# A change to a kernel

A Trainium2 kernel in Tile. Each change is traced through the code before it is run; then its result is given, and at the end why.

## The inputs

From the reference program:

~~~python
D_MODEL = 1024
BATCH = 1
SEQ = 256
DEPTH = 1
DEC_BATCH = 1
DEC_SEQ = 1024
PAST_LEN = 512
GRID_W = 64
HEAD_DIM = 64
MIX_WIDTH = D_MODEL
GROUP_WIDTH = MIX_WIDTH // 4
H_SWA = GROUP_WIDTH // HEAD_DIM
KV_SWA = H_SWA // 2
WINDOW = 128
BLOCK = 128
H_GQA = GROUP_WIDTH // HEAD_DIM
KV_GQA = H_GQA // 2
HY_CH = GROUP_WIDTH
HY_ORDER = 2
HY_BANDS = 16
HY_EMB = 2 * HY_BANDS + 1
HY_FH = 64
HY_TARGET = 1e-2
HY_FAST = 0.3
HY_SLOW = 1.5
H_GLA = 4
DV_GLA = GROUP_WIDTH // H_GLA
DK_GLA = DV_GLA // 2
GLA_RANK = 16
GLA_CHUNK = 64
GLA_NORM = 16.0
D_FF = 2816
N_MOD = 9
ROPE_THETA = 10000.0
EPS = 1e-6
IN_SIZES = (H_SWA * HEAD_DIM, KV_SWA * HEAD_DIM, KV_SWA * HEAD_DIM,
            3 * HY_CH,
            H_GQA * HEAD_DIM, KV_GQA * HEAD_DIM, KV_GQA * HEAD_DIM,
            H_GLA * DK_GLA, H_GLA * DK_GLA, H_GLA * DV_GLA, 2 * GLA_RANK, H_GLA * DV_GLA)
IN_WIDTH = sum(IN_SIZES)
kernel_name = 'hymba_style_diffusion_prefix_step'
~~~

The reference program's inputs, by name, type and shape:

~~~text
x_prompt: float32 [1, 256, 1024]
x_sample: float32 [1, 1024, 1024]
cache_swa_k: float32 [1, 1, 512, 2, 64]
cache_swa_v: float32 [1, 1, 512, 2, 64]
cache_gqa_k: float32 [1, 1, 512, 2, 64]
cache_gqa_v: float32 [1, 1, 512, 2, 64]
state_gla: float32 [1, 1, 2, 4, 32, 64]
c: float32 [1, 1024]
c_ctx: float32 [1024]
w_mod: float32 [1, 1024, 9216]
b_mod: float32 [1, 9216]
norm_g: float32 [1, 3, 1024]
ffn_w_in: float32 [1, 2, 1024, 5632]
ffn_w_out: float32 [1, 2, 2816, 1024]
w_in: float32 [1, 1024, 2592]
w_out: float32 [1, 1024, 1024]
mix_g: float32 [1, 1024]
swa_sink: float32 [1, 4]
qk_norm_g: float32 [1, 2, 64]
hy_conv_w: float32 [1, 3, 768]
hy_conv_b: float32 [1, 768]
hy_w1: float32 [1, 33, 64]
hy_b1: float32 [1, 64]
hy_w2: float32 [1, 64, 64]
hy_b2: float32 [1, 64]
hy_w3: float32 [1, 64, 1024]
hy_freq: float32 [1, 2, 64]
hy_bias: float32 [1, 2, 256]
gla_gate_w: float32 [1, 2, 16, 128]
gla_gate_b: float32 [1, 2, 128]
final_g: float32 [1024]
~~~

## The kernel

This version passes the check below. Parts that the changes do not touch are left out, as marked.

~~~python
from contextlib import ExitStack
import concourse.bass as bass
import concourse.tile as tile
from concourse import mybir
import copy
F32 = mybir.dt.float32
F32R = mybir.dt.float32r
ACTF = mybir.ActivationFunctionType
ALU = mybir.AluOpType
AX = mybir.AxisListType
PSUM = bass.MemoryType.PSUM
DRAM = bass.MemoryType.DRAM
T_LAT, T_CTX, T_ALL = 1024, 256, 1280
CHUNKS = [(0, 512), (512, 512), (1024, 256)]
EPS = 1e-6
class Env:
    def __init__(self, tc):
        self.tc = tc
        self.nc = tc.nc
        self.seq = 0
    def set_banks(self, stack, alias=(), keep=False, side=None, **banks):
        self.banks = dict(self.banks) if keep else {}
        for n, b in banks.items():
            self.banks[n] = stack.enter_context(self.tc.tile_pool(name="ps" + n, bufs=b, space=PSUM, side=side))
        for n, other in alias:
            self.banks[n] = self.banks[other]
    def with_banks(self, stack, **kw):
        other = copy.copy(self)
        other.set_banks(stack, **kw)
        return other
    def psum(self, name="a"):
        return self.banks[name].tile([128, 512], F32, tag="ps", name="ps")
    def load(self, out, in_):
        if out.dtype == F32R:
            out = out.bitcast(F32)
        if in_.dtype == F32R:
            in_ = in_.bitcast(F32)
        return self.nc.sync.dma_start(out=out, in_=in_)
def split_hi_lo(E, src, hi, lo, hi_engine="act", lo_engine="pool"):
    nc = E.nc
    if hi_engine == "act":
        nc.scalar.activation(out=hi, in_=src, func=ACTF.Copy)
    elif hi_engine == "dve":
        nc.vector.tensor_copy(hi, src)
    else:
        nc.gpsimd.tensor_copy(hi, src)
    eng = nc.gpsimd if lo_engine == "pool" else nc.vector
    low = eng.tensor_tensor(out=lo, in0=src, in1=hi.bitcast(F32), op=ALU.subtract)
    if lo_engine == "dve":
        E.last_low = low.ins
def rsqrt_into(E, pool, out, ssum, scale, n, width=512, tags=("rs_v", "rs_r", "rs_t"), tiles=None,
# ... lines 52 to 54 left out
    if tiles is None:
        tiles = [pool.tile([128, width], F32, tag=tag, name="rs") for tag in tags]
# ... lines 57 to 65 left out
R_HALF = 0.7071067811865476
MAGIC = 12582912.0
INV_2PI = 0.15915494309189535
C1, C2, C3 = 6.28125, 0.00193500518798828125, 3.01991598e-07
PI_F = 3.1415925
def dft_consts(np):
    out = {}
    for nm, J in (("lat", 8), ("ctx", 2)):
# ... lines 74 to 81 left out
        L = 128 * J
# ... lines 83 to 91 left out
def swp(a):
    return a[:, ::-1]
def fft(E, pool, J, W, stage1, dst, halves=None):
# ... lines 95 to 99 left out
    if halves is None:
        a = pool.tile([128, 2, 4, W], F32, tag="fa", name="fa")
        b = pool.tile([128, 2, 4, W], F32, tag="fb", name="fb")
# ... lines 103 to 108 left out
    def pair(f_re, f_im):
        step = f_im - f_re + J
        flat = dst.rearrange("p r j w -> p (r j) w")
        return flat[:, f_re:f_re + step + 1:step]
    g = nc.gpsimd
    c = pool.tile([128, 2, 2, W], F32, tag="fc", name="fc")
    d = pool.tile([128, 2, 2, W], F32, tag="fd", name="fd")
# ... lines 116 to 122 left out
    A, B, P, M = (pool.tile([128, 2, W], F32, tag=f"f{n}", name=f"f{n}") for n in "ABPM")
# ... lines 124 to 127 left out
    e = pool.tile([128, 2, W], F32, tag="fe", name="fe")
    f = pool.tile([128, 2, W], F32, tag="ff", name="ff")
# ... lines 130 to 134 left out
def fft_from_dft(E, pool, J, W, banks, dst):
    nc = E.nc
    if J == 2:
        keep = pool.tile([128, 2, W], F32, tag="fk", name="fk")
        nc.scalar.activation(out=keep, in_=banks[1], func=ACTF.Copy)
        def stage1(lo, n, op, out):
            nc.vector.tensor_tensor(out=out.rearrange("p r j w -> p (r j) w"), in0=banks[0], in1=keep, op=op)
    else:
        keep = {}
        for q in (2, 3):
            k = pool.tile([128, 2, 2, W], F32, tag=("fc", "fd")[q - 2], name="fk")
            nc.scalar.activation(out=k, in_=banks[q], func=ACTF.Copy)
            keep[q] = k
        def stage1(lo, n, op, out):
            q = lo // 2
            nc.vector.tensor_tensor(out=out.rearrange("p r j w -> p j r w"), in0=banks[q], in1=keep[q + 2], op=op)
    fft(E, pool, J, W, stage1, dst)
def fft_from_sbuf(E, pool, J, W, src, dst):
    nc = E.nc
    def stage1(lo, n, op, out):
        h = J // 2
        nc.vector.tensor_tensor(out=out, in0=src[:, :, lo:lo + n], in1=src[:, :, lo + h:lo + h + n], op=op)
    fft(E, pool, J, W, stage1, dst)
def alloc_banks(E, J, W):
    if J == 2:
        return [E.psum("h").rearrange("p (r w) -> p r w", r=2) for _ in range(2)]
    return [E.psum("h").rearrange("p (j r w) -> p j r w", j=2, r=2) for _ in range(4)]
def bank_at(banks, J, j, r):
    return banks[j][:, r] if J == 2 else banks[j // 2][:, j % 2, r]
def forward_dft(E, pool, J, W, load_mats, u, dst):
    nc = E.nc
    banks = alloc_banks(E, J, W)
    for j in range(J):
        m = load_mats(0, j)
        for r in range(2):
            nc.tensor.matmul(bank_at(banks, J, j, r), lhsT=m[:, r], rhs=u[:, j], start=True, stop=True)
    fft_from_dft(E, pool, J, W, banks, dst)
def hyena_mlp(E, pool, zsrc, L, w1, w2, cols, h2):
    nc = E.nc
    for c0 in range(0, L, 512):
        n = min(512, L - c0)
        h = pool.tile([64, 512], F32, tag="mz", name="mz")[:33, :n]
        E.load(h, zsrc[:, c0:c0 + n])
        for layer, w in ((0, w1), (1, w2)):
            ps = E.psum("s")[:64, :n]
            nc.tensor.matmul(ps, lhsT=w, rhs=h, start=True, stop=True)
            arg = pool.tile([64, 512], F32, tag="ma", name="ma")[:, :n]
            k = pool.tile([64, 512], F32, tag="mk", name="mk")[:, :n]
# ... lines 183 to 189 left out
            out = h2[:, c0:c0 + n] if layer else pool.tile([64, 512], F32, tag="mz", name="mh")[:, :n]
# ... lines 191 to 193 left out
def hyena_taps(E, pool, J, h2, w3, dec, hdst):
    nc = E.nc
    wv = w3.rearrange("k (d o c) -> k d o c", d=2, o=2)
    for j in range(J):
        dj = pool.tile([128, 256], F32, tag="dj", name="dj")
        E.load(dj, dec[:, j])
        for o in range(2):
            ps = E.psum("s").rearrange("p (d c) -> p d c", d=2)
            nc.tensor.matmul(ps, lhsT=h2[:, j::J], rhs=wv[:, :, o], start=True, stop=True)
            t = pool.tile([128, 2, 256], F32, tag="ht", name="ht")
# ... lines 204 to 208 left out
def hyena_spectra(E, pool, mats, J, W, SW, hsrc, dft, kdst):
    nc = E.nc
    h = J // 2
    for o in range(2):
        for g in range(256 // W):
            gs = slice(g * W, g * W + W)
            sums = [pool.tile([128, 2, h, W], F32, tag=t, name=t) for t in ("sa", "sd")]
            for lo in range(0, h, 2):
                n = min(2, h - lo)
                banks = [E.psum("h").rearrange("p (j r w) -> p j r w", r=2, w=W) for _ in range(2)]
                for q in range(2):
                    for jl in range(n):
                        j = h * q + lo + jl
                        jj = (J - j) % J
                        m0 = mats.tile([128, 2, 128], F32, tag="m0", name="m0")
                        m1 = mats.tile([128, 2, 128], F32, tag="m1", name="m1")
                        hj = mats.tile([128, 2, W], F32, tag="hj", name="hj")
# ... lines 226 to 238 left out
            for s0 in range(0, W, SW):
# ... lines 240 to 244 left out
                ks = pool.tile([128, 2, J, SW], F32, tag="ks", name="ks")
# ... lines 246 to 248 left out
def hyena_conv3(E, raw, cw, cb, out, n):
    nc = E.nc
    nc.vector.tensor_scalar(out=out, in0=raw[:, 1:n + 1], scalar1=cw[:, 1:2], scalar2=cb,
                            op0=ALU.mult, op1=ALU.add)
    nc.vector.scalar_tensor_tensor(out=out, in0=raw[:, 0:n], scalar=cw[:, 0:1], in1=out, op0=ALU.mult, op1=ALU.add)
    nc.vector.scalar_tensor_tensor(out=out, in0=raw[:, 2:n + 2], scalar=cw[:, 2:3], in1=out, op0=ALU.mult, op1=ALU.add)
def hyena(E, P, seq, zrows, cw, cb, bias, dft, kspec, mixg, y_out):
    nc = E.nc
    J = 8 if seq == "lat" else 2
    T = 128 * J
    W = 128 if seq == "lat" else 256
    G = 256 // W
    pool = P["hy"]
    def load_mats(s, j):
        m = P["hym"].tile([128, 2, 128], F32, tag="m", name="m")
        E.load(m, dft[s, j, :, 0:2])
        return m
    def token_major(part, g, tag):
        dst = pool.tile([128, J, W], F32, tag=tag, name="tm")
        for half in range(W // 128):
            m = 2 * part + (g if G == 2 else half)
            z = P["hyz"].tile([128, T], F32, tag="z", name="z")
            for c0 in range(0, T, 512):
                n = min(512, T - c0)
                raw = P["hyr"].tile([128, min(T, 512) + 2], F32, tag="raw", name="raw")[:, :n + 2]
# ... lines 274 to 287 left out
    ytm = pool.tile([128, J, 256], F32, tag="ytm", name="ytm")
    for g in range(G):
        u = token_major(0, g, "u")
        for o in range(2):
            X = pool.tile([128, 2, J, W], F32, tag="X", name="X")
            K = pool.tile([128, 2, J, W], F32, tag="K", name="K")
# ... lines 294 to 297 left out
            t1 = pool.tile([128, J, W], F32, tag="fa", name="t1")
            t2 = pool.tile([128, J, W], F32, tag="fb", name="t2")
# ... lines 300 to 306 left out
            Z = K
# ... lines 308 to 321 left out
    ss = pool.tile([128, 8], F32, tag="ss", name="ss")[:, :J]
    for j in range(J):
        sq = pool.tile([128, 256], F32, tag="fe", name="sq")
        nc.scalar.activation(out=sq, in_=ytm[:, j], func=ACTF.Square, accum_out=ss[:, j:j + 1])
    r = pool.tile([128, 8], F32, tag="r", name="r")[:, :J]
    rsqrt_into(E, P["hy"], r, ss, 1.0 / 256, J, width=8)
    for half in range(2):
        yf = P["hyz"].tile([128, T], F32, tag="z", name="yf")
# ... lines 330 to 340 left out
def gla_consts(np):
    j = np.arange(128)[:, None]
    i = np.arange(128)[None, :]
    same = (j // 64) == (i // 64)
    m = np.stack([same & (j <= i), same & (j >= i)]).astype(np.float32)
    blk = np.tile(np.kron(np.eye(2), np.ones((32, 64))), (2, 1)).astype(np.float32)
    rst = np.ones((128, 512), np.float32)
    rst[:, ::64] = 0
    return {"gmask": np.tile(m[:, :, None], (1, 1, 2, 1)).transpose(1, 0, 2, 3), "gblk": blk, "grst": rst}
def gla_prepare(E, P, seq, zq, zk, zg, gw, gb, grst):
    nc = E.nc
    T = T_LAT if seq == "lat" else T_CTX
# ... lines 353 to 355 left out
    def full(tag, p=tmp):
        return p.tile([128, T], F32, tag=tag + seq, name=tag)
    def t512(tag):
        return tmp.tile([128, 512], F32, tag=tag, name=tag)
# ... lines 360 to 362 left out
    for z in range(2):
# ... lines 364 to 380 left out
        dec = keep.tile([128, nch], F32, tag=f"dec{z}{seq}", name="dec")
# ... lines 382 to 399 left out
def gla(E, P, seq, pre, zv, zr, s0, gcol, y_out, s_out=None):
    nc = E.nc
    T = T_LAT if seq == "lat" else T_CTX
# ... lines 403 to 405 left out
    def full(tag):
        return late.tile([128, T_LAT], F32, tag=tag, name=tag)[:, :T]
    def t512(tag):
        return tmp.tile([128, 512], F32, tag=tag, name=tag)
    v = late.tile([128, 8, 256], F32, tag="v", name="v")[:, :nt]
# ... lines 411 to 413 left out
    def states(z, dec, ke):
        S = late.tile([128, 17, 128], F32, tag="S", name="S")
# ... lines 416 to 444 left out
    def outputs(z, qt, kt, S):
        for t0 in range(0, nt, 2):
            m = 2
            A = []
# ... lines 449 to 475 left out
    def gates():
        out = []
        for p in range(2):
            rd, sg = (tmp.tile([128, T], F32, tag=t + seq, name=t) for t in ("gb"[p], "qk"[p]))
            E.load(rd, zr[p])
            nc.scalar.activation(out=sg, in_=rd, func=ACTF.Exp, scale=-1.0)
            nc.scalar.activation(out=sg, in_=sg, func=ACTF.Ln, bias=1.0)
            nc.scalar.activation(out=sg, in_=sg, func=ACTF.Exp, scale=-1.0)
            nc.gpsimd.tensor_tensor(out=rd, in0=rd, in1=sg, op=ALU.mult)
            out.append(rd)
        return out
    dec0, qt0, kt0, ke0 = pre[0]
    S = states(0, dec0, ke0)
# ... lines 489 to 493 left out
    S = states(1, dec1, ke1)
# ... lines 495 to 497 left out
    spare = [keep.tile([128, T], F32, tag=t + seq, name="spare") for t in ("qt0", "kt0", "ke0", "ke1")]
# ... lines 499 to 513 left out
def attn_prep(E, pool, one, kind, raw, sw, gcols, scale, rope, dst, raw_dst=None):
    nc = E.nc
    n = raw.shape[1]
    def parts(dt=F32):
        return pool.tile([128, 2, 512], dt, tag="hl", name="hl")[:, :, :n]
    if kind == "c":
        R = one.tile([128, 512], F32, tag="R", name="R")[:, :n]
# ... lines 521 to 546 left out
    def __init__(self, kind, seq, qsp, ksp, zv, cache_v, gmix, y_dst):
        self.kind, self.seq, self.qsp, self.ksp = kind, seq, qsp, ksp
        self.zv, self.cache_v, self.gmix, self.y_dst = zv, cache_v, gmix, y_dst
        self.T = T_LAT if seq == "lat" else T_CTX
        self.nk = self.T + (512 if seq == "lat" else 0)
        self.nkt, self.nqt = self.nk // 128, self.T // 128
        self.cw = min(512, self.T)
        self.band = kind == "a" and seq == "lat"
        self.sink = kind == "a"
        self.y = {}
def attn_heads(E, P, g, pr, sink, st):
# ... lines 558 to 560 left out
    k1 = P["kt"].tile([128, nk], F32R, tag="k1", name="k1")
    k2 = P["kt"].tile([128, nk], F32R, tag="k2", name="k2")[:66]
    E.load(k1, g.ksp[128 * pr:128 * pr + 128])
    V = P["kt"].tile([128, g.nkt, 64], F32, tag="v", name="V")
    q1 = P["q"].tile([128, 2, T], F32R, tag="q1", name="q1")
    q2 = P["q"].tile([128, 2, T], F32R, tag="q2", name="q2")
# ... lines 567 to 577 left out
    mx = P["m"].tile([128, 16, 3], F32, tag="mx", name="mx")[:, :2 * nqt, :nblk]
# ... lines 579 to 595 left out
    mm = P["m"].tile([128, 16], F32, tag="mm", name="mm")[:, :n]
# ... lines 597 to 603 left out
    mt, mh, ml, et = (P["m"].tile([16, 128], dt, tag=tag, name=tag)[:n]
# ... lines 605 to 614 left out
def attn_core(E, P, g, pr, st, on_dve):
# ... lines 616 to 618 left out
    for c in range(g.T // cw):
        t0 = c * cw
        acc = [P["acc"].tile([128, cw], F32, tag="acc", name="acc") for _ in range(2)]
        O = E.psum("o")[:, :cw]
# ... lines 623 to 633 left out
        def values(j, kt, s, p, exp):
            for hh in range(2):
                mm = nc.tensor.matmul(O[64 * hh:64 * hh + 64, s], lhsT=V[:, kt], rhs=p[hh], start=j == 0, stop=j == last)
                if hh == 0:
                    E.tc.add_manual_dep(mm.ins, exp.ins.name, mybir.DependencyInfo(
                        mybir.DependencyClass.Sync, mybir.DependencyReason.DATA), reason="both heads")
        def sums(j, s, p):
            for hh in range(2):
                if j == 0:
                    continue
                E.nsum += on_dve
                eng = nc.vector if E.nsum >= 1 else nc.gpsimd
                E.nsum -= E.nsum >= 1
                eng.tensor_tensor(out=acc[hh][:, s], in0=first[hh] if j == 1 else acc[hh][:, s], in1=p[hh], op=ALU.add)
        for j, (kt, a, b) in enumerate(tiles):
# ... lines 649 to 653 left out
            for hh in range(2):
# ... lines 655 to 660 left out
                p.append(P["p"].tile([128, cw], F32, tag="p", name="p")[:, :n])
# ... lines 662 to 675 left out
        y = P["y"].tile([128, cw], F32, tag="y", name="y")
# ... lines 677 to 680 left out
        r = P["tmp"].tile([128, cw], F32, tag="rc", name="r")
        t = P["tmp"].tile([128, cw], F32, tag="rt", name="t")
# ... lines 683 to 689 left out
        if pr == 1:
            ps = E.psum("s")[:, :cw]
            for p in range(2):
                sq = P["tmp"].tile([128, cw], F32, tag="rt", name="sq")
                nc.scalar.activation(out=sq, in_=g.y[p, c], func=ACTF.Square)
                nc.tensor.matmul(ps, lhsT=E.ones128, rhs=sq, start=p == 0, stop=p == 1)
            R = P["tmp"].tile([128, cw], F32, tag="rc", name="R")
# ... lines 697 to 704 left out
    E.nsum = 0
    jobs = [(g, pr, {}) for g in groups for pr in range(2)]
    for _ in attn_heads(E, P, jobs[0][0], 0, sink, jobs[0][2]):
# ... lines 708 to 713 left out
        for _ in attn_core(E, P, g, pr, st, 0.2 if i + 1 < len(jobs) else 0.7):
# ... lines 715 to 717 left out
        for _ in ahead:
            yield
NFF = 22
LEAD = 4000
U32 = mybir.dt.uint32
def model(tc, i, o):
    nc = tc.nc
    E = Env(tc)
    top = ExitStack()
    def pool(stack, name, bufs, **k):
        return stack.enter_context(tc.tile_pool(name=name, bufs=bufs, **k))
    cst = pool(top, "cst", 1)
    dr = pool(top, "dr", 1, space=DRAM)
    def scratch(name, shape):
        return dr.tile(shape, F32, name=name)
# ... lines 733 to 737 left out
    def const(name, shape, src=None):
        t = cst.tile(shape, F32, name=name)
        E.load(t, i[name] if src is None else src)
        return t
    def loader(p):
        def ld(name, shape, src=None, dt=F32):
            t = p.tile(shape, dt, name=name)
            E.load(t, i[name] if src is None else src)
            return t
        return ld
    mod = cst.tile([128, 72, 2], F32, name="mod")
    G = cst.tile([128, 3, 8, 2], F32, name="G")
    gates = cst.tile([128, 2, 8, 2], F32, name="gates")
    E.ones128 = cst.tile([128, 128], F32, name="ones128")
    nc.vector.memset(E.ones128, 1.0)
    def make_G(n):
        for cd in range(2):
            nc.vector.scalar_tensor_tensor(out=G[:, n, :, cd], in0=mod[:, 24 * n + 8:24 * n + 16, cd], scalar=1.0,
                                           in1=normg[:, 8 * n:8 * n + 8], op0=ALU.add, op1=ALU.mult)
    def make_gate(n, s=slice(0, 8)):
        at = 48 * n + 16
        nc.vector.tensor_scalar(out=gates[:, n, s], in0=mod[:, at + s.start:at + s.stop], scalar1=0.5, scalar2=None,
                                op0=ALU.mult)
    def cond_of(c):
        return 1 if c == 2 else 0
    def xn_tiles(p, c):
        n = CHUNKS[c][1]
        return (p.tile([128, 8, n], F32R, tag=f"xh{c}", name="xh"),
                p.tile([128, 8, n], F32R, tag=f"xl{c}", name="xl"))
    def exp_ln_tables():
        tc.keep_in_program_order(nc.scalar.preload_act_table_set("natural_log_exp_and_others"))
    def chunk_rsq(P, h, c, tmp=None, on_pe=False, pin=False, R=None):
        n = CHUNKS[c][1]
        own = iter(range(0, 4096, 512))
        def tile_(name):
            if tmp is None or name == "R":
                return P["t2"].tile([128, 512], F32, tag="t2", name=name)[:, :n]
            at = next(own) * n // 512
            return tmp[:, at:at + n]
# ... lines 777 to 792 left out
        if R is None:
            R = tile_("R")
# ... lines 795 to 797 left out
    def norm_row(P, src, cd, idx, k, R, xh, xl):
        n = src.shape[1]
        t = P["t2"].tile([128, 512], F32, tag="t2", name="t")[:, :n]
# ... lines 801 to 812 left out
    def norm_mod(P, xp, h, c, idx, R=None):
        n = CHUNKS[c][1]
        if R is None:
            exp_ln_tables()
            R = chunk_rsq(P, h, c, xp.tile([128, 8 * n], F32, tag=f"xl{c}", name="tmp"))
        xh, xl = xn_tiles(xp, c)
        for k in range(8):
            norm_row(P, h[c][:, k], cond_of(c), idx, k, R, xh, xl)
        return xh, xl
    def split_block(P, src, lo_engine="pool"):
        n = src.shape[1] * src.shape[2]
        hi, lo = (P["wb"].tile([128, 512], F32R, tag="wb", name=t)[:, :n].rearrange("p (k m) -> p k m", m=src.shape[2])
                  for t in ("wh", "wl"))
        split_hi_lo(E, src, hi, lo, lo_engine=lo_engine)
        return hi, lo
    turn = [0]
    def load_raw(P, src, k=8, m=128):
        turn[0] += 1
        at = "more" if "more" in P and turn[0] % 4 == 0 else "raw"
        raw = P[at].tile([128, 1024], F32, tag="raw", name="raw")[:, :k * m].rearrange("p (k m) -> p k m", k=k)
        E.load(raw, src)
        return raw
    def load_w(P, src, k=8, m=128, lo_engines=("pool", "pool")):
        raw = load_raw(P, src, k, m)
        per = min(k, 512 // m)
        blocks = [split_block(P, raw[:, a:a + per], lo_engines[a // per]) for a in range(0, k, per)]
        return tuple((lambda q, r=r: blocks[q // per][r][:, q % per]) for r in range(2))
    def mm3(ps, w, x, nk, start=True, stop=True, loose=False):
        (wh, wl), (xh, xl) = w, x
        for k in range(nk):
            nc.tensor.matmul(ps, lhsT=wh(k), rhs=xh(k), start=start and k == 0, stop=False, skip_group_check=loose)
            nc.tensor.matmul(ps, lhsT=wh(k), rhs=xl(k), start=False, stop=False, skip_group_check=loose)
            nc.tensor.matmul(ps, lhsT=wl(k), rhs=xh(k), start=False, stop=stop and k == nk - 1, skip_group_check=loose)
    def at(t, sl=None):
        return (lambda k: t[:, k]) if sl is None else (lambda k: t[:, k, sl])
    HALVES = ("b11", "b21", "b22", "t1", "t2", "t3", "t4")
    def half_tiles(p):
        return {n: tuple(p.tile([128, 4, 512], F32R, tag=n + r, name=n) for r in "hl") for n in HALVES}
    def hidden_ctx(P, idx, X, keep):
        W = {}
        def prepare(f):
            if f < NFF:
                with tc.high_priority(offset=LEAD if f else 0):
                    W[f] = [load_w(P, i["w1"][idx, f, s], lo_engines=("dve", "dve" if s else "pool"))
                            for s in range(2)]
        prepare(0)
        yield
        for f in range(NFF):
# ... lines 861 to 864 left out
            with tc.high_priority(offset=LEAD):
                g = P["t2"].tile([128, 512], F32, tag="t2", name="g")[:, :T_CTX]
# ... lines 867 to 870 left out
    def hidden_lat(P, idx, X, keep):
        W = {}
        def t512(name):
            return P["t2"].tile([128, 512], F32, tag="t2", name=name)
# ... lines 875 to 880 left out
                def both(eng, x, y, op, name):
                    t = t512(name).rearrange("p (k m) -> p k m", m=128)
                    eng.tensor_tensor(out=t, in0=x, in1=y, op=op)
                    return t
# ... lines 885 to 899 left out
        for f in range(NFF):
            prepare(f + 1)
            w = W.pop(f)
            def product(ps, a, b, start=True, stop=True):
                mm3(ps, (at(w[a][0]), at(w[a][1])), (at(X[b][0]), at(X[b][1])), 4, start, stop, loose=True)
            p6, p1, p5, p7 = (E.psum("l") for _ in range(4))
            product(p6, "s2", "t2")
            product(p1, "a11", "b11")
            with tc.high_priority(offset=LEAD):
                u = t512("u")
                nc.scalar.activation(out=u, in_=p1, func=ACTF.Copy)
                nc.vector.tensor_tensor(out=u, in0=p6, in1=u, op=ALU.add)
            product(p5, "s1", "t1")
            with tc.high_priority(offset=LEAD):
                up1 = t512("up1")
                nc.vector.tensor_tensor(out=up1, in0=p5, in1=u, op=ALU.add)
            product(p7, "s3", "t3")
            with tc.high_priority(offset=LEAD):
                nc.vector.tensor_tensor(out=up1, in0=p7, in1=up1, op=ALU.add)
            product(p1, "a12", "b21", start=False)
            with tc.high_priority(offset=LEAD):
                g0 = t512("g0")
                nc.scalar.activation(out=g0, in_=p1, func=ACTF.Silu)
            product(p5, "s4", "b22", start=False)
            with tc.high_priority(offset=LEAD):
                g1 = t512("g1")
                nc.vector.tensor_tensor(out=g1, in0=p5, in1=u, op=ALU.add)
                nc.scalar.activation(out=g1, in_=g1, func=ACTF.Silu)
                nc.gpsimd.tensor_tensor(out=g1, in0=g1, in1=up1, op=ALU.mult)
                E.load(keep[f][:, 512:T_LAT], g1)
            product(p7, "a22", "t4", start=False)
            with tc.high_priority(offset=LEAD):
                nc.vector.tensor_tensor(out=u, in0=p7, in1=u, op=ALU.add)
                nc.gpsimd.tensor_tensor(out=g0, in0=g0, in1=u, op=ALU.mult)
                E.load(keep[f][:, :512], g0)
            yield
    def halves(P, idx, xb, src, R, X):
        def tile_(name):
            return xb.tile([128, 512], F32, tag="xb", name=name)
        def rows(k, c):
            t = tile_("x")
            E.load(t, src(k, c))
            sh, sc = mod[:, 24 * idx + k, 0:1], G[:, idx, k, 0:1]
            nc.vector.tensor_tensor(out=t, in0=t, in1=R[c], op=ALU.mult)
            nc.scalar.activation(out=t, in_=t, func=ACTF.Identity, bias=sh, scale=sc)
            return t
        def put(name, k, t, eng="dve"):
            split_hi_lo(E, t, X[name][0][:, k], X[name][1][:, k], lo_engine=eng)
        def minus(x, y, out=None):
            t = tile_("d") if out is None else out
            nc.vector.tensor_tensor(out=t, in0=x, in1=y, op=ALU.subtract)
            return t
        for k in range(4):
# ... lines 953 to 966 left out
            yield
    def sum_rsq(P, tiles, n, R, work):
        ps = E.psum("h")[:, :n]
        for k, t in enumerate(tiles):
            nc.scalar.activation(out=t, in_=t, func=ACTF.Square)
            nc.tensor.matmul(ps, lhsT=E.ones128, rhs=t, start=k == 0, stop=k == 7)
        rsqrt_into(E, None, R, ps, 1.0 / 1024, n, tiles=[work() for _ in range(3)], pin=True, sq_engine=nc.vector)
    def second(P, idx, c, keep, h):
        t0, n = CHUNKS[c]
        cd = cond_of(c)
        W = {}
        def prepare(f):
            if f < NFF:
                with tc.high_priority(offset=LEAD):
                    g = P["gr"].tile([128, 512], F32, tag="gr", name="g")[:, :n]
                    E.load(g, keep[f][:, t0:t0 + n])
                    if n == 512:
                        gh, gl = (P["gs"].tile([128, 512], F32R, tag="gs", name="gs") for _ in range(2))
                    else:
                        both = P["gs"].tile([128, 512], F32R, tag="gs", name="gs")
                        gh, gl = both[:, :n], both[:, n:2 * n]
                    split_hi_lo(E, g, gh, gl, lo_engine="dve")
                    W[f] = load_w(P, i["w2"][idx, f].rearrange("p (k m) -> p k m", k=8),
                                  lo_engines=("dve", "dve")), gh, gl
        per = 512 // n
        prepare(0)
        banks = [E.psum("o") for _ in range(8 // per)]
        for f in range(NFF):
            prepare(f + 1)
            (wh, wl), gh, gl = W.pop(f)
            for d in range(8):
                ps = banks[d // per][:, d % per * n:d % per * n + n]
                first = f == 0 and d % per == 0
                mm3(ps, (lambda k: wh(d), lambda k: wl(d)), (lambda k: gh, lambda k: gl), 1, start=first,
                    stop=f == NFF - 1, loose=True)
            if f < NFF - 1:
                yield
        with tc.high_priority(offset=LEAD):
            for d in range(8):
                nc.vector.scalar_tensor_tensor(out=h[:, d], in0=banks[d // per][:, d % per * n:d % per * n + n],
                                               scalar=gates[:, idx, d, cd:cd + 1], in1=h[:, d], op0=ALU.mult, op1=ALU.add)
        yield
    po = ExitStack()
    E.set_banks(po, l=5, h=2, o=1, alias=(("s", "h"),))
    R_ = dict(side="right")
    wst, xst, hst = ExitStack(), ExitStack(), ExitStack()
    WP = dict(raw=pool(wst, "raw", 3), wb=pool(wst, "wb", 11))
    fs, cs_ = ExitStack(), ExitStack()
    P = dict(WP, t2=pool(fs, "t2", 9, **R_), more=pool(fs, "more", 1, **R_))
    xs = pool(hst, "xs", 1)
    cp, xb = pool(cs_, "cp", 1, **R_), pool(cs_, "xb", 7, **R_)
    hid = [[scratch(f"hid{n}_{f}", [128, T_ALL]) for f in range(NFF)] for n in range(2)]
    cT = cp.tile([128, 8, 32], F32, name="cT")
    nc.vector.memset(cT, 0.0)
    cT2 = cp.tile([128, 8, 2], F32, name="cT2")
    E.load(cT2, i["condT"])
    msel = cst.tile([128, 4], F32, name="msel")
# ... lines 1024 to 1026 left out
    E.ident = const("ident", [128, 128])
    nc.scalar.activation(out=cT[:, :, :2], in_=cT2, func=ACTF.Silu)
    xv = i["xT"].rearrange("(k p) t -> p k t", p=128)
    def mod_pair(p, t, stage, cT):
# ... lines 1031 to 1039 left out
        r = P["t2"].tile([128, 512], F32, tag="t2", name="mrow")[:, :128]
# ... lines 1041 to 1047 left out
    Xc = tuple(cp.tile([128, 8, T_CTX], F32R, name=n) for n in ("xch", "xcl"))
    hc = []
    Rc = cp.tile([128, T_CTX], F32, name="rc")
    Rl = [cp.tile([128, 512], F32, name=f"rl{c}") for c in range(2)]
    def xtile():
        return xb.tile([128, 512], F32, tag="xb", name="x")
    def open_ctx():
# ... lines 1055 to 1059 left out
        for k in range(8):
            t = P["t2"].tile([128, 512], F32, tag="t2", name="sq")[:, :T_CTX]
# ... lines 1062 to 1069 left out
        rsqrt_into(E, None, Rc, ps, 1.0 / 1024, T_CTX, pin=True, sq_engine=nc.vector,
                   tiles=[P["t2"].tile([128, 512], F32, tag="t2", name="rs")[:, :T_CTX] for _ in range(3)])
    stages = []
    def stage(s):
        if not stages:
            n, r = HALVES[len(staged) // 2], "hl"[len(staged) % 2]
            staged.append(0)
            t = xs.tile([128, 2048], F32, tag=n + r, name="stg")
            stages.extend(t[:, a:a + 1024] for a in (0, 1024))
        return stages.pop(0)
    staged = []
    run = hidden_ctx(P, 0, Xc, hid[0])
    for k in range(8):
# ... lines 1083 to 1085 left out
        if k == 0:
            open_ctx()
            with tc.high_priority(offset=16):
                next(run)
        norm_row(P, hc[k], 1, 0, k, Rc, *Xc)
    next(run)
    next(run)
    def xrow(k, c):
        return xv[:, k, 512 * c:512 * c + 512]
    XL = half_tiles(xs)
    for c in range(2):
        tiles = []
        def stream(c=c):
            for k in range(8):
                t = xtile()
                E.load(t, xrow(k, c))
                yield t
        sum_rsq(P, stream(), 512, Rl[c], xtile)
    for _ in halves(P, 0, xb, xrow, Rl, XL):
        next(run)
    for _ in run:
        pass
    cs_.close()
    ms = ExitStack()
    mp = pool(ms, "mp", 1, **R_)
    scb = mp.tile([128, 2, 1024], F32, name="scb")
    E.load(scb, i["cond"].partition_broadcast(128))
    tc.keep_in_program_order(nc.scalar.activation(out=scb, in_=scb, func=ACTF.Silu))
    fing = const("final_g", [128, 8])
    mixg = const("mix_g", [128, 8])
    def mod_tile(t, sp):
        w = sp.tile([128, 1024], F32, tag="stg", name="stg")
        E.load(w, i["wmT"][t - 16])
        part = mp.tile([128, 2, 2], F32, tag="part", name="part")
        for half in range(2):
            cols = slice(512 * half, 512 * half + 512)
            for cd in range(2):
                junk = mp.tile([128, 512], mybir.dt.bfloat16, tag="junk", name="junk")
                nc.vector.scalar_tensor_tensor(out=junk, in0=w[:, cols], scalar=1.0, in1=scb[:, cd, cols], op0=ALU.mult,
                                               op1=ALU.mult, accum_out=part[:, half, cd:cd + 1])
        nc.vector.scalar_tensor_tensor(out=mod[:, t], in0=part[:, 0], scalar=bmod[:, t:t + 1], in1=part[:, 1],
                                       op0=ALU.add, op1=ALU.add)
    SEQS = (("lat", slice(0, T_LAT), 8, 128, 16), ("ctx", slice(T_LAT, T_ALL), 2, 256, 128))
    kspec = {nm: scratch("ks" + nm, [2, 256 // W, 128, 2, J, W]) for nm, ts, J, W, SW in SEQS}
    def filters():
        for nm, ts, J, W, SW in SEQS:
            taps = scratch("tap" + nm, [2, 128, J, 2, 256])
            with ExitStack() as st:
                fp = pool(st, "fl" + nm, 1, **R_)
                ld = loader(fp)
                w1, w2 = ld("hy_w1", [33, 64]), ld("hy_w2", [64, 64])
                cols = ld("hy_cols", [64, 4])
                h2 = fp.tile([64, 128 * J], F32, name="h2")
                with ExitStack() as st2:
                    yield from hyena_mlp(E, pool(st2, "fm" + nm, 1, **R_), i["zf_" + nm], 128 * J, w1, w2, cols, h2)
                with ExitStack() as st2:
                    w3 = loader(pool(st2, "fw" + nm, 1, **R_))("hy_w3", [64, 1024])
                    yield from hyena_taps(E, pool(st2, "ft" + nm, 2, **R_), J, h2, w3, i["dec_" + nm], taps)
            with ExitStack() as st:
                yield from hyena_spectra(E, pool(st, "fs" + nm, 1, **R_), pool(st, "fx" + nm, 4, **R_), J, W, SW, taps, i["dft_" + nm],
                                         kspec[nm])
    run = hidden_lat(P, 0, XL, hid[0])
    next(run)
    sps = ExitStack()
    sp = pool(sps, "sp", 1, **R_)
    nmod, side_job = 16, filters()
    for f, _ in enumerate(run):
        with tc.high_priority(offset=LEAD):
            for _ in range(3):
                next(side_job, None)
            if f >= 10:
                mod_tile(nmod, sp)
                nmod += 1
    for _ in side_job:
        pass
    sps.close()
    po.close()
    hst.close()
    po = ExitStack()
    E.set_banks(po, o=8, alias=(("h", "o"),))
    gst = ExitStack()
    P.update(gr=pool(gst, "gr", 2, **R_), gs=pool(gst, "gs", 4, **R_))
    sp = pool(gst, "sp", 2, **R_)
    xp = pool(xst, "xn", 1)
    hp = pool(gst, "h", 1, **R_)
    h, X2 = [None] * 3, [None] * 3
    def leave(c):
        t0, n = CHUNKS[c]
        X2[c] = norm_mod(P, xp, h, c, 1)
        E.load(hview[:, :, t0:t0 + n], h[c])
    for c, (t0, n) in enumerate(CHUNKS):
        h[c] = hp.tile([128, 8, n], F32, name=f"h{c}")
        E.load(h[c], xv[:, :, t0:t0 + n])
        for f, _ in enumerate(second(P, 0, c, hid[0], h[c])):
            if nmod < 72:
                with tc.issue_after(E.last_low):
                    mod_tile(nmod, sp)
                nmod += 1
                if nmod == 40:
                    make_G(1)
                    make_gate(0)
                if nmod == 72:
                    make_G(2)
                    make_gate(1)
            if c == 2 and f in (2, 8):
                leave(f // 6)
    leave(2)
    gst.close()
    ms.close()
    fs.close()
    po.close()
    po = ExitStack()
    E.set_banks(po, a=2)
    ips = ExitStack()
    P = dict(WP, zev=pool(ips, "zev", 2, **R_))
    prs = ExitStack()
    E.set_banks(prs, p=1, keep=True)
    prc, prep = pool(prs, "prc", 1), pool(prs, "prep", 2)
    ld = loader(prc)
    E.blk2, cos, sin = ld("blk2", [128, 128]), ld("cos", [128, T_LAT]), ld("sin", [128, T_LAT])
    def evac(ps, n, m=128):
        z = P["zev"].tile([128, 512], F32, tag="zev", name="zev")[:m, :n]
        nc.scalar.activation(out=z, in_=ps, func=ACTF.Copy)
        return z
    def proj_fm(*ts):
        m = 32 if ts[0] == 16 else 128
        w = {t: load_w(P, i["wig"] if t == 16 else i["wi"][t], 8, m) for t in ts}
        for c, (t0, n) in enumerate(CHUNKS):
            for t in ts:
                ps = E.psum()[:m, :n]
                mm3(ps, w[t], (at(X2[c][0]), at(X2[c][1])), 8)
                E.load(zf[t][:, t0:t0 + n], evac(ps, n, m))
    def proj_tm(b):
        w = [load_w(P, i["wit"][b, s], 4, 256) for s in range(2)]
        wh = lambda k: w[k // 4][0](k % 4)
        wl = lambda k: w[k // 4][1](k % 4)
        for c, (t0, n) in enumerate(CHUNKS):
            for tt in range(n // 128):
# ... lines 1224 to 1235 left out
    def attn_pools(st, n, **side):
        return dict(kt=pool(st, "akt" + n, 2, **side), q=pool(st, "aq" + n, 2, **side), m=pool(st, "am" + n, 2, **side),
                    p=pool(st, "ap" + n, 6, **side), acc=pool(st, "aacc" + n, 4, **side), y=pool(st, "ay" + n, 4, **side),
                    tmp=pool(st, "at" + n, 1, **side), rs=pool(st, "ars" + n, 1, **side))
    def run_hyena(st, E, nm):
        ts, W = next((s[1], s[3]) for s in SEQS if s[0] == nm)
        HP = {n: pool(st, n + nm, b, **R_) for n, b in (("hy", 1), ("hyr", 1), ("hyz", 1), ("hym", 4))}
        ld = loader(pool(st, "hyc" + nm, 1, **R_))
        cw, cb = ld("hy_cw", [128, 6, 3]), ld("hy_cb", [128, 6])
        bias = ld("hy_bias", [128, 2, 256], i["hy_bias"].partition_broadcast(128))
        yield from hyena(E, HP, nm, [z[:, ts] for z in zf[:6]], cw, cb, bias, i["dft_" + nm], kspec[nm], mixg[:, 2:4],
                         ysc[1][:, ts])
    hys = ExitStack()
    lat = run_hyena(hys, E.with_banks(hys, h=5, alias=(("s", "h"),), **R_), "lat")
    for _ in range(2):
        next(lat)
    for t in (1, 3, 5):
        proj_fm(t)
    for _ in lat:
        pass
    hys.close()
    gq, gk = const("gq", [128, 2]), const("gk", [128, 2])
    sink = const("sink", [128, 4])
    E.sinkrow = {nm: const("sink_" + nm, [n, 2]) for nm, n in (("lat", 16), ("ctx", 4))}
    qsp, ksp = {}, {}
    def key_rows(kind, nm, cs):
        return ksp[kind, nm].rearrange("(h s p) t -> p (h s) t", h=2, s=2)[:, :, cs]
    for kind in "ac":
# ... lines 1264 to 1267 left out
        raw = prep.tile([128, 512], F32, tag="raw", name="raw")
        E.load(raw, i["ck_" + kind])
        attn_prep(E, prep, prc, "a", raw, None, None, 1.0, None, key_rows(kind, "lat", slice(T_LAT, T_LAT + 512)))
    def proj_heads(kind, row):
        w = load_w(P, i["wi"][(8 if kind == "a" else 11) + row])
        for c, (t0, n) in enumerate(CHUNKS):
            ps = E.psum()[:, :n]
            mm3(ps, w, (at(X2[c][0]), at(X2[c][1])), 8)
            raw = prep.tile([128, 512], F32, tag="raw", name="raw")[:, :n]
# ... lines 1277 to 1279 left out
            if lat:
                sw = prc.tile([128, 512], F32, tag="sw", name="sw")
# ... lines 1282 to 1302 left out
    proj_heads("c", 2)
    prs.close()
    cts = ExitStack()
    EH = E.with_banks(cts, h=2, alias=(("s", "h"),), **R_)
    with tc.high_priority(offset=LEAD):
        for _ in run_hyena(cts, EH, "ctx"):
            pass
    def run_attention(E, A, nm):
        ts = dict((s[0], s[1]) for s in SEQS)[nm]
        groups = [Group(kind, nm, qsp[kind, nm], ksp[kind, nm], ztm[0][ts, vcol:vcol + 128], i["cv_" + kind],
                        mixg[:, y0 // 128:y0 // 128 + 2], ysc[y0 // 256][:, ts])
                  for kind, vcol, y0 in (("a", 0, 0), ("c", 128, 512))]
        for _ in attention(E, A, groups, sink):
            pass
    def run_gla(E, st):
        P = {n: pool(st, n, 1, **R_) for n in ("glc", "glt", "glk", "gll")}
# ... lines 1319 to 1322 left out
        E.gblk, E.blk64 = ld("gblk", [128, 128]), ld("blk64", [128, 128])
        E.gmask = ld("gmask", [128, 2, 2, 128]).bitcast(U32)
        E.gatt = [[cp.tile([128, 2, 128], F32, name=f"ga{z}{hd}") for hd in range(4)] for z in range(2)]
# ... lines 1326 to 1331 left out
        def run(n):
            ts = span[n]
            return gla(E, P, n, pre[n], ztm[1][ts], [zf[14][:, ts], zf[15][:, ts]], i["s0"] if n == "lat" else None,
                       mixg[:, 6:8], ysc[3][:, ts], o["new_s"] if n == "ctx" else None)
        lat, ctx = run("lat"), run("ctx")
        def prepare(n):
            pre[n].append(next(prep[n]))
# ... lines 1339 to 1342 left out
        for _ in range(2):
            prepare("ctx")
        for _ in lat:
            pass
        for _ in ctx:
            pass
    EC = E.with_banks(cts, x=1, a=2, o=1, alias=(("s", "x"),), **R_)
    with tc.high_priority(offset=LEAD):
        run_attention(EC, attn_pools(cts, "c", **R_), "ctx")
    proj_fm(15)
    proj_tm(1)
    cts.close()
    ips.close()
    xst.close()
    wst.close()
    po.close()
    po = ExitStack()
    E.set_banks(po, x=2, a=2, s=1, o=1, g=2)
    ats = ExitStack()
    gls = ExitStack()
    run_gla(E, gls)
    gls.close()
    cp = pool(ats, "atc", 1)
    E.ident_r, E.mask_r = cp.tile([128, 128], F32R, name="ident_r"), cp.tile([128, 640], F32R, name="mask_r")
    with ExitStack() as st:
        mask = loader(pool(st, "atm", 1))("mask", [128, 640])
        nc.scalar.activation(out=E.ident_r, in_=E.ident, func=ACTF.Copy)
        nc.scalar.activation(out=E.mask_r, in_=mask, func=ACTF.Copy)
    with tc.high_priority(offset=LEAD):
        run_attention(E, attn_pools(ats, ""), "lat")
    fs = ExitStack()
    P = dict(raw=pool(fs, "raw", 4, **R_), wb=pool(fs, "wb", 12, **R_), t2=pool(fs, "t2", 9, **R_))
    cs_ = ExitStack()
    xp2 = pool(cs_, "xn2", 1, **R_)
    Rl = [xp2.tile([128, 512], F32, name=f"rl{c}") for c in range(2)]
    hsc2 = scratch("hsc2", [1024, T_ALL])
    hv2 = hsc2.rearrange("(k p) t -> p k t", p=128)
    def load_y(c, p):
        t0, n = CHUNKS[c]
        yh, yl = xn_tiles(p, c)
        for k in (2, 3, 6, 7, 0, 1, 4, 5):
            t = P["t2"].tile([128, 512], F32, tag="t2", name="yr")[:, :n]
            E.load(t, ysc[k // 2][128 * (k % 2):128 * (k % 2) + 128, t0:t0 + n])
            split_hi_lo(E, t, yh[:, k], yl[:, k], lo_engine="dve")
        return yh, yl
    def w_out(c, Y, bank, tiles):
        t0, n = CHUNKS[c]
        cd = cond_of(c)
        for d in range(8):
            w = load_w(P, i["wo"][d])
            ps = E.psum(bank)[:, :n]
            t = tiles(d)
            E.load(t, hview[:, d, t0:t0 + n])
            mm3(ps, w, (at(Y[0]), at(Y[1])), 8)
            nc.vector.scalar_tensor_tensor(out=t, in0=ps, scalar=mod[:, 40 + d, cd:cd + 1], in1=t,
                                           op0=ALU.mult, op1=ALU.add)
            E.load(hv2[:, d, t0:t0 + n], t)
            yield t
    h2st = ExitStack()
    h2 = pool(h2st, "h2", 1, **R_).tile([128, 8, T_CTX], F32, name="h2")
    Y = load_y(2, xp2)
    for _ in w_out(2, Y, "g", lambda d: h2[:, d]):
        pass
    ats.close()
    po.close()
    po = ExitStack()
    E.set_banks(po, l=6, h=1, a=1)
    h = [None, None, h2]
    with ExitStack() as st:
        xp, hq = pool(st, "xy", 1), pool(st, "hq", 8)
        Y = [load_y(c, xp) for c in range(2)]
        Xc = norm_mod(P, xp2, h, 2, 2)
        for c in range(2):
            exp_ln_tables()
            sum_rsq(P, w_out(c, Y[c], "l", lambda d: hq.tile([128, 512], F32, tag="hq", name="hq")), 512, Rl[c],
                    lambda: hq.tile([128, 512], F32, tag="hq", name="rs"))
    h2st.close()
    hst = ExitStack()
    XL = half_tiles(pool(hst, "xs", 1))
    xb = pool(cs_, "xb", 7, **R_)
    run = hidden_ctx(P, 1, Xc, hid[1])
    next(run)
    next(run)
    for _ in halves(P, 2, xb, lambda k, c: hv2[:, k, 512 * c:512 * c + 512], Rl, XL):
        next(run)
    for _ in run:
        pass
    cs_.close()
    for _ in hidden_lat(P, 1, XL, hid[1]):
        pass
    po.close()
    hst.close()
    po = ExitStack()
    E.set_banks(po, o=8, alias=(("h", "o"),))
    gst = ExitStack()
    P.update(gr=pool(gst, "gr", 3, **R_), gs=pool(gst, "gs", 6, **R_))
    hp, xp = pool(gst, "h", 1), pool(gst, "fin", 1)
    def finish(c):
# ... lines 1441 to 1443 left out
        with tc.high_priority(offset=LEAD if last else 0):
            R = chunk_rsq(P, h, c, xp.tile([128, 8 * n], F32, tag=f"tmp{c}", name="tmp"), on_pe=last)
            out = xp.tile([128, 8, n], F32, tag=f"out{c}", name="out")
# ... lines 1447 to 1457 left out
    for c, (t0, n) in enumerate(CHUNKS):
        h[c] = hp.tile([128, 8, n], F32, name=f"h{c}")
        E.load(h[c], hv2[:, :, t0:t0 + n])
        for f, _ in enumerate(second(P, 1, c, hid[1], h[c])):
            if c == 2 and f in (2, 8):
                finish(f // 6)
    finish(2)
    gst.close()
    fs.close()
    po.close()
    top.close()
def layout(np, x):
    f = lambda a: np.ascontiguousarray(a)
    x = {k: np.asarray(v) for k, v in x.items()}
    D, FF = 1024, 128 * NFF
    col = lambda v, n: f(v.reshape(n, 128).T)
    d = {}
    d["xT"] = f(np.concatenate([x["x_sample"][0], x["x_prompt"][0]], 0).T)
    cond = np.stack([x["c"][0], x["c_ctx"]])
    d["cond"] = f(cond)
    d["condT"] = f(cond.reshape(2, 8, 128).transpose(2, 1, 0))
    wm = x["w_mod"][0]
    pairs_m = [(t, 8 + t) for t in range(8)]
# ... lines 1481 to 1490 left out
    cols = [512 + 128 * t for t in range(6)] + [1792, 1920] + [0, 128, 256] + [1280, 1408, 1536] + [2336, 2464]
    pairs = lambda a, n: np.swapaxes(a.reshape(*a.shape[:-1], 2, 64), -1, -2).reshape(a.shape) if 8 <= n < 14 else a
    d["wi"] = f(np.stack([pairs(wi[:, :, c:c + 128], n) for n, c in enumerate(cols)]))
    d["wig"] = f(wi[:, :, 2304:2336])
    tm = [np.concatenate([wi[:, :, 384:512], wi[:, :, 1664:1792]], 2), wi[:, :, 2048:2304]]
    d["wit"] = f(np.stack(tm).reshape(2, 128, 2, 4, 256).transpose(0, 2, 1, 3, 4))
    d["wo"] = f(x["w_out"][0].reshape(8, 128, 8, 128).transpose(2, 1, 0, 3))
    for kind, nm in (("a", "swa"), ("c", "gqa")):
        d["ck_" + kind] = f(x[f"cache_{nm}_k"][0, 0].transpose(2, 1, 0).reshape(128, 512))
        d["cv_" + kind] = f(x[f"cache_{nm}_v"][0, 0].reshape(512, 128))
    d["sink"] = f(np.tile(x["swa_sink"], (128, 1)))
# ... lines 1502 to 1518 left out
def shape_consts(np):
# ... lines 1520 to 1523 left out
    d["msel"] = np.tile(np.eye(32)[:, [0, 1, 0, 1]], (4, 1)).astype(np.float32)
    d["msel"] *= np.kron(np.tile(np.eye(2), (2, 1)), np.ones((32, 2))).astype(np.float32)
# ... lines 1526 to 1536 left out
OUT_SHAPES = {"y": (1024, 1280), "new_va": (256, 128), "new_vc": (256, 128), "new_ka": (128, 256),
              "new_kc": (128, 256), "new_s": (2, 128, 64)}
def outputs(np, r):
    y = r["y"].T
    kv = lambda a: np.ascontiguousarray(a).reshape(1, 1, 256, 2, 64)
    keys = lambda a: np.ascontiguousarray(a.reshape(64, 2, 256).transpose(2, 1, 0))[None, None]
    return (np.ascontiguousarray(y[1024:])[None], np.ascontiguousarray(y[:1024])[None], keys(r["new_ka"]),
            kv(r["new_va"]), keys(r["new_kc"]), kv(r["new_vc"]), r["new_s"].reshape(1, 1, 2, 4, 32, 64))
def kernel(**inputs):
# ... lines 1546 to 1550 left out
    for name, a in layout(np, inputs).items():
        arrays[f"in_{name}"] = a
        i[name] = nc.dram_tensor(f"in_{name}", a.shape, mybir.dt.from_np(a.dtype), kind="ExternalInput").ap()
    for name, shape in OUT_SHAPES.items():
        o[name] = nc.dram_tensor(f"out_{name}", shape, F32, kind="ExternalOutput").ap()
    with tile.TileContext(nc, schedule_with_timeline_sim=True) as tc:
        model(tc, i, o)
    r = run_bass_kernel_spmd(nc, [arrays], core_ids=[0])
    return outputs(np, {name: r.results[0][f"out_{name}"] for name in OUT_SHAPES})
~~~

## The check

Each version is built for the chip and then run in the instruction-level simulator with its race detector on. The run must end, and the outputs must be finite and agree with the reference within bounds. A version can fail by a data race, a semaphore race, a deadlock, NaN or inf, wrong values, a read of memory that it has not written, or a refusal by the build. The simulator fills memory that was never written with NaN and refuses most reads of bytes that still belong to an earlier tile. Tile gives a tile its slot at its first write; tiles of one tag take their slots in the order in which the code first writes them, while other ready work may be reordered; a deadlock over slots is found when the kernel is built. The race detector takes semaphore waits and drains, with what follows from them, as order. Queue order serves between TensorE's matmuls and transposes, except in the row-tile case below; on another engine it does not order a compute instruction's write after an earlier compute instruction's read, whatever the distance. It also counts as data races, when nothing orders them, two engines on one PSUM bank and 32-partition quadrant, reads included; two matmuls from different row tiles of one tiling mode into one bank and quadrant; and two Pool instructions in which different Q7 cores both read or both write the same 16 partitions, the cores being counted from each operand's start partition. A wait on an engine's compute instruction covers its earlier compute instructions. Most reads of SBUF or PSUM bytes last written under another tensor's name are refused, padding included.

## Change 1, to the kernel above

~~~diff
--- before.py
+++ after.py
@@ -1106,15 +1106,18 @@
     for _ in run:
         pass
     cs_.close()
+    def both_conds(p):
+        t = p.tile([128, 2, 1024], F32, name="scb")
+        E.load(t, i["cond"].partition_broadcast(128))
+        tc.keep_in_program_order(nc.scalar.activation(out=t, in_=t, func=ACTF.Silu))
+        return t
     ms = ExitStack()
     mp = pool(ms, "mp", 1, **R_)
-    scb = mp.tile([128, 2, 1024], F32, name="scb")
-    E.load(scb, i["cond"].partition_broadcast(128))
-    tc.keep_in_program_order(nc.scalar.activation(out=scb, in_=scb, func=ACTF.Silu))
+    scb = both_conds(mp)
     fing = const("final_g", [128, 8])
     mixg = const("mix_g", [128, 8])
-    def mod_tile(t, sp):
-        w = sp.tile([128, 1024], F32, tag="stg", name="stg")
+    def mod_tile(t, sp, mp=mp, scb=scb, tag="stg"):
+        w = sp.tile([128, 1024], F32, tag=tag, name="stg")
         E.load(w, i["wmT"][t - 16])
         part = mp.tile([128, 2, 2], F32, tag="part", name="part")
         for half in range(2):
@@ -1146,19 +1149,14 @@
                                          kspec[nm])
     run = hidden_lat(P, 0, XL, hid[0])
     next(run)
-    sps = ExitStack()
-    sp = pool(sps, "sp", 1, **R_)
     nmod, side_job = 16, filters()
+    nff1 = 60
     for f, _ in enumerate(run):
         with tc.high_priority(offset=LEAD):
             for _ in range(3):
                 next(side_job, None)
-            if f >= 10:
-                mod_tile(nmod, sp)
-                nmod += 1
     for _ in side_job:
         pass
-    sps.close()
     po.close()
     hst.close()
     po = ExitStack()
@@ -1177,16 +1175,14 @@
         h[c] = hp.tile([128, 8, n], F32, name=f"h{c}")
         E.load(h[c], xv[:, :, t0:t0 + n])
         for f, _ in enumerate(second(P, 0, c, hid[0], h[c])):
-            if nmod < 72:
+            if nmod < nff1:
                 with tc.issue_after(E.last_low):
                     mod_tile(nmod, sp)
                 nmod += 1
+                if nmod == 24:
+                    make_gate(0)
                 if nmod == 40:
                     make_G(1)
-                    make_gate(0)
-                if nmod == 72:
-                    make_G(2)
-                    make_gate(1)
             if c == 2 and f in (2, 8):
                 leave(f // 6)
     leave(2)
@@ -1400,9 +1396,20 @@
             yield t
     h2st = ExitStack()
     h2 = pool(h2st, "h2", 1, **R_).tile([128, 8, T_CTX], F32, name="h2")
+    mp2 = pool(h2st, "mp2", 1, **R_)
     Y = load_y(2, xp2)
-    for _ in w_out(2, Y, "g", lambda d: h2[:, d]):
+    scb2 = both_conds(mp2)
+    def columns(steps, upto):
+        nonlocal nmod
+        for t in steps:
+            if nmod < upto:
+                with tc.issue_after(E.last_low):
+                    mod_tile(nmod, P["raw"], mp2, scb2, "raw")
+                nmod += 1
+            yield t
+    for _ in columns(w_out(2, Y, "g", lambda d: h2[:, d]), 64):
         pass
+    make_G(2)
     ats.close()
     po.close()
     po = ExitStack()
@@ -1414,8 +1421,9 @@
         Xc = norm_mod(P, xp2, h, 2, 2)
         for c in range(2):
             exp_ln_tables()
-            sum_rsq(P, w_out(c, Y[c], "l", lambda d: hq.tile([128, 512], F32, tag="hq", name="hq")), 512, Rl[c],
+            sum_rsq(P, columns(w_out(c, Y[c], "l", lambda d: hq.tile([128, 512], F32, tag="hq", name="hq")), 72), 512, Rl[c],
                     lambda: hq.tile([128, 512], F32, tag="hq", name="rs"))
+    make_gate(1)
     h2st.close()
     hst = ExitStack()
     XL = half_tiles(pool(hst, "xs", 1))
~~~

### Trace

1. Hunks in order.
 - `both_conds(p)` wraps the `scb` load and in-place Silu. `mod_tile` gains defaults `mp`, `scb`, `tag`.
 - The `hidden_lat(P, 0, …)` loop loses pool `sp` (bufs 1) and its `mod_tile` calls. `nff1 = 60` is added.
 - In the first `second` loops the bound is `nff1`, `make_gate(0)` moves to `nmod == 24`, and `make_G(2)` and `make_gate(1)` leave.
 - Pool `mp2` (right, in `h2st`), `scb2`, and generator `columns`, which puts `wmT` rows in `P["raw"]`, tag "raw". It wraps `w_out(2)` up to 64, then `make_G(2)`.
 - The two `sum_rsq` calls wrap `w_out` in `columns(..., 72)`. `make_gate(1)` comes before `h2st.close()`.

2. Are all columns 16..71 still written? `second` yields 21 times for f 0..20 and once at the end, so 22 per chunk and 66 in all. `nmod` goes 16 to 60 in 44 yields, the end of chunk 1. `w_out(2)` yields 8 times; the bound 64 lets four through, columns 60..63. `w_out(0)` yields 8 times, columns 64..71; `w_out(1)` adds none. Every column is written once, and the last index is `wmT[55]`, as before.

3. First reader of `gates[:, 0]`: the closing `scalar_tensor_tensor` of chunk 0, traced after 21 yields. `make_gate(0)` runs after yield 8 and reads `mod[:, 16:24]`, columns 16..23, just completed. The order in the code is write, gate, read, and Tile tracks that dependency.

4. First reader of idx 1: `leave(0)` at c == 2, f == 2, after 47 yields. `make_G(1)` at `nmod == 40` reads columns 32..39 after yield 24, and the shifts 24..31 are older. Satisfied.

5. `w_out` reads `mod[:, 40 + d]`, columns 40..47, complete after yield 32. `make_G(2)` reads 24*2+8 = 56 to 63; columns 56..59 come from the first part and 60..63 from `columns`. The next `norm_mod(P, xp2, h, 2, 2)` reads `G[:, 2]` and shifts 48..55, all written earlier. `halves(P, 2, …)` comes later still.

6. `make_gate(1)` has `at = 64` and reads 64..71. Does the consumer exhaust the generator? `sum_rsq` enumerates all of `tiles` with no break, so all eight steps of c = 0 run. The reader, `second(P, 1, …)`, is much later. Closed by the loop in `sum_rsq`.

7. Python scoping: `nonlocal nmod` names a local of `model`, bound before. `columns` takes `P` when called, and by then it is the dict with `raw` (4), `wb` (12), `t2` (9). The defaults of `mod_tile` hold the old `mp` and `scb`, whose stack `ms` closes later; could a new call use them? No: `columns` passes `mp2, scb2`.

8. `scb2`: the DMA writes the whole [128, 2, 1024], Silu rewrites it in place, and DVE reads it. `part[:, half, cd]` gets all four values before it is read. `junk` is only written. All operands are in SBUF and start at partition 0, so the different-quadrant case of the Trainium skill's VectorE page does not arise. The instructions match the old ones.

9. `issue_after(E.last_low)`: `w_out` calls `load_w` with pool for lo, so it does not move `last_low`. In the first use it is the last `load_y(2, …)` subtract; in the second, the last of `load_y(1, …)`. Both exist and precede the `mod_tile` traced. Edges point from later to earlier DVE work, so no cycle forms from them alone.

10. Can the shared "raw" slots deadlock? Order for `w_out(2)`: wo0, mod60, wo1, mod61, wo2, mod62, wo3, mod63, wo4. The fifth tile, wo2, needs a freed slot, such as wo0's, freed by its splits, which need `wb` slots; later splits need `wb` slots freed by matmuls on Y. The sixth, mod62, needs one too, such as mod60's, freed by DVE reads that need `scb2` and `last_low`. `last_low` needs `ysc` and `t2` slots only, neither behind a raw tile. For c = 0 the same holds, with `load_y(0)` and `load_y(1)` traced before. A later `hidden_ctx` with LEAD takes raw slots after these in first-write order, and the mod tiles do not depend on it. `hq` has 8 slots and each `w_out` tile is squared within `sum_rsq` before the `rs` tiles. No cycle.

11. The Silu for `scb2` goes through `tc.keep_in_program_order`, as the table preloads do. All its predecessors are earlier work, and `exp_ln_tables()` follows later. On a missing table, the Trainium skill's ScalarE page says a compiler pass puts a load before each activation that needs one, so an Exp of attention that falls beside it changes cost only.

12. Space at `w_out(2)`, bytes per partition, with `ats` still open.
 - Left: printed `cst` tiles with `bmod` and `normg` about 2560; `atc` 512 + 2560 = 3072; kt 2*(6144+6144+3072) = 30720; q 32768; m about 2*2304 = 4608; p 12288; acc 8192; y 8192; tmp 4096; rs 6144. Sum 112640.
 - Right: raw 16384, wb 24576, t2 18432, xn2 4096+16384 = 20480, h2 8192. Sum 88064.
 - `mp2`: 8192 + 1024 + 32 = 9248.
 - Total 209952, against about 212,800, leaving about 2,900. Attention, `attn_heads` and the constants are partly left out, so an unseen tile could take some of it; the printed tiles fit.

13. In the next phase the left side holds `xy` 65536 and `hq` 16384, far less than attention. `h2st.close()` frees `mp2` before `xb` opens. In the `hidden_lat` phase space shrinks by 4 KiB. Pools close last-opened first on the right: `mp2` and `h2` go while `xn2` stays. Removing `sps` takes no needed wait with it, since its only tile, "stg", goes too.

14. PSUM is not touched by any new instruction. The new `wmT` loads read an input, so no DRAM write races.

15. Weighing: no certain fault was found. The riskiest new access is `make_G(2)` reading columns 56..63, closed by the bound 64 reached in four of eight `w_out(2)` steps. The remaining risk is the margin of about 2,900 bytes beside left-out lines, then slot order in "raw". The forecast is a pass.

Verdict before the run: it passes the check (chance of passing: 86 in 100).

### Result

The version passed the check. It also gave the right result on a Trainium2 chip.

## Why change 1 passed

A near version read memory that it had not written, or went out of bounds:

~~~text
RuntimeError: Attempt to read data for sbuf tensor gates_86 (id: 8) accessed memory that's uninitialized
~~~

From that version to this one:

~~~diff
--- before.py
+++ after.py
@@ -1180,7 +1180,8 @@
                     mod_tile(nmod, sp)
                 nmod += 1
+                if nmod == 24:
+                    make_gate(0)
                 if nmod == 40:
                     make_G(1)
-                    make_gate(0)
             if c == 2 and f in (2, 8):
                 leave(f // 6)
~~~

`second(P, 0, …)` for chunk 0 yields 21 times, then its closing `scalar_tensor_tensor` reads `gates[:, idx, d, cd:cd + 1]`, then it yields a 22nd time. The change removes `mod_tile` from the `hidden_lat` loop, so `nmod` is still 16 when chunk 0 begins.

`nmod` is therefore 37 at that read. `if nmod == 24:` fires after yield 8, when columns 16 to 23, which `make_gate(0)` reads, have just been completed. So the gates are written before their reader.

The near version kept `make_gate(0)` under `if nmod == 40:`, which is reached at yield 24, in chunk 1, after chunk 0's read. Its message names `gates_86` as uninitialized, which matches. The message does not name the reading instruction; it is likely that closing one.

In the kernel before the change, the columns made during `hidden_lat` gave a head start. With 22 trips there, `nmod` would be 28, and 40 would come 12 yields into chunk 0. The rule, from the code and the message, is that Tile orders accesses as the code traces them and cannot supply a write traced after its read.

The trace in hindsight. The forecast was right. Step 3 decided it, with step 2's count of columns.
Step 10 is false in "needs `ysc` and `t2` slots only": the subtract also reads `hi`, written by the ScalarE copy in `split_hi_lo`, and writes a Y tile. Neither waits on a raw tile.
Step 9's "in the second, the last of `load_y(1, …)`" rests on left-out lines: `norm_mod(P, xp2, h, 2, 2)` is traced in between and `norm_row` may move `E.last_low`.
Step 12's sums recount to 209952, with about 2,900 left; the pass settles the doubt over unseen tiles and the slot order in "raw". Step 15 ranked `make_G(2)` riskiest; the near run shows `make_gate(0)` was the place that broke.

To carry over. When a change delays work that is spread over a generator's yields, recount the counter at each trigger such as `if nmod == 40:` and compare it with the first reader, including readers inside the generator before its last yield.
